# A change to a kernel

A Trainium2 kernel in raw Bass. Each change is traced through the code before it is run; then its result is given, and at the end why.

## The inputs

From the reference program:

~~~python
D_MODEL = 1024
BATCH = 1
SEQ = 256
DEPTH = 2
DEC_BATCH = 8
DEC_SEQ = 8
PAST_LEN = 1024
PAGE_SIZE = 128
N_EVEN = (DEPTH + 1) // 2
N_ODD = DEPTH // 2
D_A = D_MODEL // 2
DH_A = 64
H_A = D_A // DH_A
R_DECAY = 64
R_ICLR = 64
R_GATE = 128
A_PROJ = 3 * D_A + R_DECAY + R_ICLR + R_GATE
GN_EPS = 64e-5
D_B = D_MODEL // 2
H_B = 4
C_B = D_B // H_B
CHUNK = 128
D_C = D_MODEL // 2
H_C = 8
DH_C = D_C // H_C
CONV_W = 4
LRU_C = 8.0
D_D = D_MODEL // 2
H_D = 8
DH_D = D_D // H_D
DILATED = ((128, 1), (512, 4), (2048, 16))
WINDOW_MAX = 2048
ATT_BLOCK = 128
N_BUCKETS = 32
BUCKET_MAX_DIST = WINDOW_MAX
NEG_BIG = -1e30
N_GROUPS = 4
EXP_PER_GROUP = 4
N_EXPERTS = N_GROUPS * EXP_PER_GROUP
TOP_K_INNER = 2
D_EXPERT = 512
NORM_EPS = 1e-6
kernel_name = 'hybrid_rwkv7_gmlp_rglru_dilated_hmoe_step'
~~~

The reference program's inputs, by name, type and shape:

~~~text
x_prompt: float32 [1, 256, 1024]
x_sample: float32 [8, 8, 1024]
state_wkv: float32 [1, 8, 8, 64, 64]
state_shift: float32 [1, 8, 1792]
state_conv: float32 [1, 8, 3, 512]
state_rglru: float32 [1, 8, 512]
cache_k: float32 [1, 8, 1024, 8, 64]
cache_v: float32 [1, 8, 1024, 8, 64]
norm_mix: float32 [2, 1024]
norm_ffn: float32 [2, 1024]
norm_final: float32 [1024]
w_in_even: float32 [1, 1024, 2816]
w_out_even: float32 [1, 1024, 1024]
shift_mu: float32 [1, 1792]
decay_w0: float32 [1, 512]
decay_up: float32 [1, 64, 512]
iclr_a0: float32 [1, 512]
iclr_up: float32 [1, 64, 512]
gate_up: float32 [1, 128, 512]
key_k: float32 [1, 512]
key_a: float32 [1, 512]
bonus_r_k: float32 [1, 8, 64]
lnx_g: float32 [1, 512]
lnx_b: float32 [1, 512]
sgu_norm_g: float32 [1, 512]
sgu_norm_b: float32 [1, 512]
sgu_w: float32 [1, 4, 128, 128]
sgu_b: float32 [1, 4, 128]
w_in_odd: float32 [1, 1024, 2560]
w_out_odd: float32 [1, 1024, 1024]
conv_w: float32 [1, 4, 512]
conv_b: float32 [1, 512]
rgate_w: float32 [1, 8, 64, 64]
rgate_b: float32 [1, 512]
igate_w: float32 [1, 8, 64, 64]
igate_b: float32 [1, 512]
lru_lambda: float32 [1, 512]
rel_bias: float32 [32, 8]
router_group_w: float32 [2, 1024, 4]
router_group_b: float32 [2, 4]
router_expert_w: float32 [2, 1024, 16]
router_expert_b: float32 [2, 16]
exp_w_gate: float32 [2, 16, 1024, 512]
exp_w_up: float32 [2, 16, 1024, 512]
exp_w_down: float32 [2, 16, 512, 1024]
~~~

## The kernel

This version passes the check below. Parts that the changes do not touch are left out, as marked.

~~~python
from contextlib import ExitStack
import concourse.bass as bass
from concourse import mybir
F32 = mybir.dt.float32
F32R = mybir.dt.float32r
ALU = mybir.AluOpType
ACT = mybir.ActivationFunctionType
AX = mybir.AxisListType.X
P = 128
D = 1024
KT = D // P
TP = 256
NB, NS = 8, 8
TS = NB * NS
T = TP + TS
HT = 4
A_TILES = 14
NE = 16
# ... lines 19 to 24 left out
OLD_KEYS = FAR + NEAR
NEG = -1e30
IN0_CHUNKS, OUT_CHUNKS, IN1_CHUNKS, EXPERT_CHUNKS = 11, 4, 10, 6
MOE_CHUNKS = NE * EXPERT_CHUNKS
# ... lines 29 to 74 left out
def decoder_layers(nc, ins, outs, stop=None):
    with ExitStack() as ctx:
# ... lines 77 to 79 left out
        def S(name):
            if name not in made:
                made[name] = ctx.enter_context(nc.semaphore(name))
            return made[name]
        xt = sb("xt", [P, KT, T])
        h32 = sb("h32", [P, KT, T])
        h_hi = sb("h_hi", [P, KT, T], F32R)
        h_lo = sb("h_lo", [P, KT, T], F32R)
        raw = sb("raw", [P, RAW_RING, CHUNK_ELEMS])
        w_hi = sb("w_hi", [P, W_RING, CHUNK_ELEMS], F32R)
        w_lo = sb("w_lo", [P, W_RING, CHUNK_ELEMS], F32R)
        hid = sb("hid", [P, HT, T])
        hid_hi = sb("hid_hi", [P, HT, T], F32R)
        hid_lo = sb("hid_lo", [P, HT, T], F32R)
        consts = sb("consts", [P, NCONST])
        params = sb("params", [P, NPARAM])
        router = sb("router_sb", [P, 2, KT, 20])
        small = sb("small", [P, 380])
        ARENA = 22144
        ARENA_AT = 229344 - 4 * ARENA
        def overlay(name, at, shape, dt):
            return nc.alloc_sbuf_tensor_at(name, shape, dt, offset=ARENA_AT + 4 * at)
        arena = overlay("arena", 0, [P, ARENA], F32)
# ... lines 103 to 108 stand in the diff
            return consts[0:rows, at:at + n]
        def par(name, i):
            return params[:, PCOL[name][0] + i:PCOL[name][0] + i + 1]
        def par_over(name, n, inner):
            at = PCOL[name][0]
            return params[:, at:at + n].unsqueeze(2).broadcast_to((P, n, inner))
        def take(at, *shape, part=P):
            n = 1
            for s in shape:
                n *= s
            assert at + n <= ARENA, (at, n)
            v = arena[0:part, at:at + n]
            if len(shape) == 2:
                return v.rearrange("p (a b) -> p a b", a=shape[0])
            if len(shape) == 3:
                return v.rearrange("p (a b c) -> p a b c", a=shape[0], b=shape[1])
            if len(shape) == 4:
                return v.rearrange("p (a b c d) -> p a b c d", a=shape[0], b=shape[1], c=shape[2])
            return v
        ident, ones, head_ones = const("ident"), const("ones"), const("head_ones")
        lt = small[:, 0:60].rearrange("p (a b) -> p a b", a=3)
# ... lines 130 to 136 left out
        s_root, s_rstd = take(NE * T, T), take(NE * T + T, T)
        logits_ch = s_root[0:20, :]
        gates_ch = s_rstd[0:16, :]
        gate_all = take(0, NE * T)
# ... lines 141 to 179 left out
        def load_chunk(eng, c):
            if RAW_LAST[c] is not None:
                eng.wait_ge(S("w_lo_made"), RAW_LAST[c] + 1)
            eng.dma_start(raw_chunk(c), ins["stream"][c]).then_inc(S(f"raw_loaded{RAW_SLOT[c]}"), 16)
        def split_hi(eng, c):
# ... lines 185 to 189 left out
            eng.activation(hi_slot(W_SLOT[c]), raw_chunk(c), ACT.Copy).then_inc(S("w_hi_made"), 1)
        def split_lo(eng, c):
            if c >= STREAM:
                return
            eng.wait_ge(S("w_hi_made"), c + 1)
            eng.tensor_tensor(lo_slot(W_SLOT[c]), raw_chunk(c), hi_slot(W_SLOT[c]), ALU.subtract).then_inc(S("w_lo_made"), 1)
# ... lines 196 to 204 left out
        def norm_act(eng, i, split, ready=None, between=None):
# ... lines 206 to 212 left out
            eng.activation(s_root, ps[:, 0, 0:T], ACT.Sqrt, bias=eps_norm, scale=1.0 / D).then_inc(S("norm_root"), 1)
            if split:
                norm_split_hi(eng, i)
        def norm_split_hi(eng, i):
            for q in range(2):
                eng.wait_ge(S("norm_h"), KT * i + 4 * (q + 1))
                eng.activation(h_hi[:, 4 * q:4 * q + 4, :], h32[:, 4 * q:4 * q + 4, :], ACT.Copy).then_inc(S("norm_hi"), 1)
# ... lines 220 to 233 left out
        def norm_split_lo(eng, i):
            for q in range(2):
                eng.wait_ge(S("norm_hi"), 2 * i + q + 1)
                eng.tensor_tensor(h_lo[:, 4 * q:4 * q + 4, :], h32[:, 4 * q:4 * q + 4, :],
                                  h_hi[:, 4 * q:4 * q + 4, :], ALU.subtract).then_inc(S("norm_lo"), 1)
        def half_product(eng, bank, slot, m, x_hi, x_lo, k0, start, stop):
            hi, lo = (v(slot).rearrange("p (k n) -> p k n", k=4) for v in (hi_slot, lo_slot))
            cols = slice(P * m, P * m + P)
            for k in range(4):
                eng.matmul(ps[:, bank, 0:T], hi[:, k, cols], x_hi[:, k0 + k, :], start=(start and k == 0), stop=False)
                eng.matmul(ps[:, bank, 0:T], hi[:, k, cols], x_lo[:, k0 + k, :], start=False, stop=False)
                mm = eng.matmul(ps[:, bank, 0:T], lo[:, k, cols], x_hi[:, k0 + k, :], start=False, stop=(stop and k == 3))
            return mm
        def dense_products(eng, at):
# ... lines 248 to 258 left out
            def up(c, e, it=None):
                more = 0 if it is None else 2 * HT * it
                for half in range(2):
                    chunk_ready(c + half, it)
                    for m in range(HT):
                        if e % NE and half == 0:
# ... lines 265 to 267 left out
            def down(c, e, it=None):
                eng.wait_ge(S("hid_lo_made"), e + 1 + (0 if it is None else it))
                for half in range(2):
                    chunk_ready(c + half, it)
                    for m in range(HT):
                        if half and (e + 1) % NE:
                            eng.wait_ge(S("down_added"), 2 * HT * e + m + 1 + (0 if it is None else 2 * HT * it))
                        elif half:
                            eng.wait_ge(S("final_added"), KT * (e // NE) + m + 1)
                        mm = half_product(eng, 4 + m, (c - at + half) % 2, m, hid_hi, hid_lo, 0, True, True)
                        mm.then_inc(S("tile_done"), 1)
            return gate, up, down
        def moe_pe(eng, layer, at):
            ni, e0 = 1 + 2 * layer, NE * layer
# ... lines 282 to 316 left out
        def dense_pe(eng, layer, at):
            ni, e0 = 1 + 2 * layer, NE * layer
# ... lines 319 to 331 left out
            for e in range(NE):
# ... lines 333 to 336 left out
            eng.wait_ge(S("gate_rows"), 16 * layer + NE)
            with eng.Fori(0, NE - 1) as it:
# ... lines 339 to 341 left out
            down(at + MOE_CHUNKS - 2, e0 + NE - 1)
            for name, n in (("turned_route", 4), ("gathered", 8), ("hid_turned", NE), ("moved", 32)):
                eng.sem_inc(S(name), n)
        def moe_act(eng, layer, at, taken):
            ni, e0 = 1 + 2 * layer, NE * layer
# ... lines 347 to 356 left out
            def keep_tokens(n):
# ... lines 358 to 360 left out
                eng.activation(h_tok[0:b - a, i, 512 * half:512 * half + 512], ps[0:b - a, n % 4, :], ACT.Copy).then_inc(S("h_kept"), 1)
# ... lines 362 to 374 left out
        def dense_split_hi(eng, at, c, it=None):
# ... lines 376 to 378 left out
            eng.activation(hi_slot((c - at) % 2), raw_chunk(c), ACT.Copy).then_inc(S("w_hi_made"), 1)
        def dense_split_lo(eng, at, c, it=None):
            eng.wait_ge(S("w_hi_made"), c + 1 + (0 if it is None else EXPERT_CHUNKS * it))
            n = (c - at) % 2
            eng.tensor_tensor(lo_slot(n), raw_chunk(c), hi_slot(n), ALU.subtract).then_inc(S("w_lo_made"), 1)
        def dense_act(eng, layer, at):
            ni, e0 = 1 + 2 * layer, NE * layer
            norm_split_hi(eng, ni)
            def silu(e, it=None):
                if e:
                    eng.wait_ge(S("hid_lo_made"), e + (0 if it is None else it))
                for m in range(HT):
                    eng.wait_ge(S("tile_done"), tile(at + 1 if it is None else at + 5, m) + (0 if it is None else EXPERT_TILES * it))
                    eng.activation(hid[:, m, :], ps[:, m, 0:T], ACT.Silu).then_inc(S("silu_made"), 1)
                    if m % 2:
                        dense_split_hi(eng, at, (at + (2 if e == e0 else 6)) + m // 2, it)
            def hidden(e, it=None):
                eng.wait_ge(S("hid_made"), e + 1 + (0 if it is None else it))
                eng.activation(hid_hi[:, :, :], hid[:, :, :], ACT.Copy).then_inc(S("hid_hi_made"), 1)
            silu(e0)
            dense_split_hi(eng, at, at + 4)
            dense_split_hi(eng, at, at + 5)
            eng.wait_ge(S("gates_back"), layer + 1)
            eng.activation(gates_ch, ps[0:16, 0, 0:T], ACT.Copy).then_inc(S("gates_ch"), 1)
            for e in range(NE):
                eng.wait_ge(S("gate_bc"), 16 * layer + e + 1)
                eng.activation(gate_all[:, T * e:T * e + T], ps[:, 1 + e % 3, 0:T], ACT.Copy).then_inc(S("gate_rows"), 1)
            hidden(e0)
            with eng.Fori(0, NE - 1) as it:
                silu(e0 + 1, it)
# ... lines 409 to 415 stand in the diff
            split_lo(eng, at)
            split_lo(eng, at + 1)
            norm_dve(eng, ni, f"norm_ffn{layer}", False)
            def over(v, m):
                return v.broadcast_to((P, 3, m))
            eng.wait_ge(S("logits_tok"), layer + 1)
            eng.tensor_copy(lt[:, 0:2, :], ps[:, 5, 0:40].rearrange("p (a b) -> p a b", a=2)).then_inc(S("routed"), 1)
            eng.tensor_copy(lt[0:64, 2, :], ps[0:64, 5, 40:60]).then_inc(S("routed"), 1)
            eng.wait_ge(S("routed"), 2 * layer + 2)
            r = [rs[:, i, :].unsqueeze(2) for i in range(12)]
            first4 = const("first")[:, 0:4].unsqueeze(1).broadcast_to((P, 3, 4))
            first16 = const("first")[:, 4:20].unsqueeze(1).broadcast_to((P, 3, 16))
            lg, le = lt[:, :, 0:4], lt[:, :, 4:20]
            next_reads(eng, eng.tensor_reduce(r[0], lg, AX, ALU.max))
            next_reads(eng, eng.tensor_tensor(ra[:, :, 0:4], lg, over(r[0], 4), ALU.is_equal))
            next_reads(eng, eng.tensor_tensor(ra[:, :, 0:4], ra[:, :, 0:4], first4, ALU.mult))
            next_reads(eng, eng.tensor_reduce(r[1], ra[:, :, 0:4], AX, ALU.max))
            next_reads(eng, eng.tensor_tensor(ra[:, :, 0:4], ra[:, :, 0:4], over(r[1], 4), ALU.is_equal))
            eng.tensor_tensor(rb[:, :, 0:4], lg, over(r[0], 4), ALU.subtract).then_inc(S("group_shifted"), 1)
            for i in range(4):
                last = eng.tensor_copy(rc[:, :, 4 * i:4 * i + 4], ra[:, :, i:i + 1].broadcast_to((P, 3, 4)))
            next_reads(eng, last)
            next_reads(eng, eng.tensor_tensor(le, le, rc[:, :, 0:16], ALU.mult))
            next_reads(eng, eng.tensor_scalar(rc[:, :, 0:16], rc[:, :, 0:16], 1.0, -NEG, ALU.subtract, ALU.mult))
# ... lines 440 to 451 left out
            eng.tensor_tensor(r[6], r[3], r[2], ALU.subtract).then_inc(S("pair_shifted"), 1)
# ... lines 453 to 473 left out
        def dense_dve(eng, layer, at):
            ni, e0 = 1 + 2 * layer, NE * layer
# ... lines 476 to 482 left out
            def hidden(e, it=None):
# ... lines 484 to 486 left out
                eng.tensor_tensor(hid[:, :, :], hid[:, :, :], ps[:, 4:8, 0:T], ALU.mult).then_inc(S("hid_made"), 1)
                eng.wait_ge(S("hid_hi_made"), e + 1 + more)
                eng.tensor_tensor(hid_lo[:, :, :], hid[:, :, :], hid_hi[:, :, :], ALU.subtract).then_inc(S("hid_lo_made"), 1)
# ... lines 490 to 492 left out
                    more = 0 if it is None else 2 * HT * it
                    eng.wait_ge(S("tile_done"), tile(at + MOE_CHUNKS - 2 if it is None else at + 6, m) + (0 if it is None else EXPERT_TILES * it))
                    if e > e0 or it is not None:
                        v = 2 * HT * (e - 1) + m + 1
                        if v > 0:
                            eng.wait_ge(S("down_added"), v + more)
                    eng.tensor_tensor(xt[:, m, :], xt[:, m, :], ps[:, 4 + m % HT, 0:T], ALU.add).then_inc(S(done), 1)
                    if m % HT == HT - 1 and c is not None:
                        dense_split_lo(eng, at, c + m // HT, it)
            for c in range(2, 6):
                dense_split_lo(eng, at, at + c)
            eng.wait_ge(S("gate_rows"), 16 * layer + NE)
            gated(e0)
            hidden(e0)
            with eng.Fori(0, NE - 1) as it:
                dense_split_lo(eng, at, at + 6, it)
                dense_split_lo(eng, at, at + 7, it)
                gated(e0 + 1, it)
                add_down(e0, it, at + 8)
                dense_split_lo(eng, at, at + 10, it)
                dense_split_lo(eng, at, at + 11, it)
# ... lines 514 to 520 stand in the diff
            return eng.value_load(flag[0:1, 0:1], min_val=0, max_val=1)
        TOKEN_TILES = ((0, 128), (128, 256), (256, 320))
        flag = small[:, 378:379].bitcast(mybir.dt.int32)
        h_tok = take(0, 3, D)
# ... lines 525 to 533 stand in the diff
        GATE_BANK, UP_BANK, TURN_BANK, DOWN_BANK, MOVE_BANK = 0, 1, 2, 3, 5
        GATHER_BANKS = (7, 5)
        SCATTERED = ((), (0, 1, 2), (3, 4, 5), (6, 7))
        def expert_chunk(at, e):
            return at + (EXPERT_CHUNKS * e - 2 if e else 0)
        def sorted_pe(eng, layer, at):
            e0 = NE * layer
            def product(c, q, bank, between=None):
                xh, xl = x_hi[:, q % 2], x_lo[:, q % 2]
                for n in range(2):
                    eng.wait_ge(S("x_lo_made"), 2 * (4 * layer + q) + n + 1)
                    eng.wait_ge(S("w_lo_made"), c + n + 1)
                    hi, lo = (v(W_SLOT[c + n]).rearrange("p (k n) -> p k n", k=4) for v in (hi_slot, lo_slot))
                    out = ps[:, bank, :]
                    for k in range(4):
                        eng.matmul(out, xh[:, 4 * n + k, :], hi[:, k, :], start=(n == 0 and k == 0), stop=False)
                        eng.matmul(out, xh[:, 4 * n + k, :], lo[:, k, :], start=False, stop=False)
                        mm = eng.matmul(out, xl[:, 4 * n + k, :], hi[:, k, :], start=False, stop=(n == 1 and k == 3))
                    mm.then_inc(S("tile_done"), 4)
                    if n == 0 and between is not None:
                        between()
            def turn(e):
                eng.wait_ge(S("hid_made"), e0 + e + 1)
                if e0 + e:
                    eng.wait_ge(S("hid_lo_made"), e0 + e)
                for f in range(HT):
                    mm = eng.transpose(ps[:, TURN_BANK, P * f:P * f + P], h_tok_hid[:, P * f:P * f + P], ident)
                mm.then_inc(S("hid_turned"), 1)
            def down(c, e):
                eng.wait_ge(S("hid_lo_made"), e0 + e + 1)
                for n in range(2):
                    if e % 4 == 0 and 4 * layer + e // 4:
                        eng.wait_ge(S("y_kept"), 2 * (4 * layer + e // 4 - 1) + n + 1)
                    eng.wait_ge(S("w_lo_made"), c + n + 1)
                    hi, lo = (v(W_SLOT[c + n]).rearrange("p (k n) -> p k n", k=4) for v in (hi_slot, lo_slot))
                    out = ps[:, DOWN_BANK + n, :]
                    for k in range(HT):
                        eng.matmul(out, ht_hi[:, k, :], hi[:, k, :], start=(e % 4 == 0 and k == 0), stop=False)
                        eng.matmul(out, ht_hi[:, k, :], lo[:, k, :], start=False, stop=False)
                        mm = eng.matmul(out, ht_lo[:, k, :], hi[:, k, :], start=False, stop=(e % 4 == 3 and k == HT - 1))
                    mm.then_inc(S("tile_done"), 4)
            def gather(q):
                for half in range(2):
                    if q >= 2:
                        eng.wait_ge(S("down_added"), 2 * HT * e0 + 32 * (q - 2) + 4 * (6, 7)[half])
                    for k in range(4):
                        for i, (a, b) in enumerate(TOKEN_TILES):
                            mm = eng.matmul(ps[:, GATHER_BANKS[half], P * k:P * k + P], h_tok[0:b - a, i, 512 * half + P * k:512 * half + P * k + P],
                                            select[0:b - a, q, i, :], start=(i == 0), stop=(i == 2))
                    mm.then_inc(S("gathered"), 1)
            def scatter(q, ks):
                for k in ks:
                    eng.wait_ge(S("y_kept"), 2 * (4 * layer + q) + k // 4 + 1)
                    if k >= 3 and q == 3:
# ... lines 588 to 595 stand in the diff
                for i, (a, b) in enumerate(TOKEN_TILES):
                    mm = eng.matmul(ps[:, 1 + g, T:PG], select[0:b - a, g, i, :], gates_tok[0:b - a, i, :], start=(i == 0), stop=(i == 2))
                mm.then_inc(S("turned_route"), 1)
            eng.wait_ge(S("h_kept"), 6 * layer + 6)
            eng.wait_ge(S("select_made"), 4 * layer + 1)
            gather(0)
            for g in range(4):
                eng.wait_ge(S("select_made"), 4 * layer + g + 1)
                place_rows(g)
            for e in range(NE):
                q, i = e // 4, e % 4
                c = expert_chunk(at, e)
                if e0 + e:
                    eng.wait_ge(S("silu_made"), HT * (e0 + e))
                product(c, q, GATE_BANK, (lambda: turn(e - 1)) if e else None)
                if e:
                    down(c + 2, e - 1)
                if i == 3 and q < 3:
                    gather(q + 1)
                if e0 + e:
                    eng.wait_ge(S("hid_made"), e0 + e)
                if e == 0:
                    eng.wait_ge(S("route_kept"), 4 * layer + 4)
                product(c + (4 if e else 2), q, UP_BANK)
                if q and i < 3:
                    scatter(q - 1, SCATTERED[i + 1])
            turn(NE - 1)
            down(at + MOE_CHUNKS - 2, NE - 1)
            eng.wait_ge(S("down_added"), 2 * HT * e0 + 96)
            scatter(3, range(KT))
            for name, n in (("gates_back", 1), ("gate_bc", NE)):
                eng.sem_inc(S(name), n)
        def sorted_act(eng, layer, at):
            e0 = NE * layer
            def hid_split(e):
                eng.wait_ge(S("hid_turned"), e0 + e + 1)
                eng.activation(ht_hi, ps[:, TURN_BANK, :].rearrange("p (k n) -> p k n", k=HT), ACT.Copy).then_inc(S("hid_hi_made"), 1)
            def y_keep(q, half):
                c = expert_chunk(at, 4 * q + 4) + 2 if q < 3 else at + MOE_CHUNKS - 2
# ... lines 635 to 641 stand in the diff
                   .then_inc(S("x_hi_made"), 1)
            x_split(0, 0)
# ... lines 644 to 650 stand in the diff
                q, i = e // 4, e % 4
                c = expert_chunk(at, e)
                if e:
                    hid_split(e - 1)
                last = at + MOE_CHUNKS
                todo = [n for n in range(c + 4, c + (10 if e else 8)) if n < last]
                for n in todo[0:1]:
                    split_hi(eng, n)
                eng.wait_ge(S("tile_done"), tiles_through(c + 1))
                eng.activation(h_tok_hid, ps[:, GATE_BANK, :], ACT.Silu).then_inc(S("silu_made"), HT)
                for n in todo[1:3]:
                    split_hi(eng, n)
                if q and i == 0:
                    y_keep(q - 1, 0)
                    y_keep(q - 1, 1)
                for n in todo[3:4]:
                    split_hi(eng, n)
                if q < 3 and i == 3:
                    x_split(q + 1, 0)
                    x_split(q + 1, 1)
                for n in todo[4:]:
                    split_hi(eng, n)
            hid_split(NE - 1)
            y_keep(3, 0)
            y_keep(3, 1)
            for name, n in (("norm_hi", 2), ("gates_ch", 1), ("gate_rows", NE)):
                eng.sem_inc(S(name), n)
        def sorted_dve(eng, layer, at):
            e0 = NE * layer
            def hid_split(e):
                eng.wait_ge(S("hid_hi_made"), e0 + e + 1)
                eng.tensor_tensor(ht_lo, ps[:, TURN_BANK, :].rearrange("p (k n) -> p k n", k=HT), ht_hi, ALU.subtract).then_inc(S("hid_lo_made"), 1)
            def add(q, ks):
                for k in ks:
                    eng.wait_ge(S("moved"), 32 * layer + 8 * q + k + 1)
                    mm = eng.tensor_tensor(xt[:, k, :], xt[:, k, :], ps[:, MOVE_BANK + k % 3, 0:T], ALU.add)
                    if q < 3:
                        mm.then_inc(S("down_added"), 4)
                    else:
                        mm.then_inc(S("final_added"), 1)
            def x_split(q, half):
                eng.wait_ge(S("x_hi_made"), 2 * (4 * layer + q) + half + 1)
# ... lines 693 to 698 stand in the diff
                last.then_inc(S("select_made"), 1)
            x_split(0, 0)
            x_split(0, 1)
            split_lo(eng, at + 2)
            split_lo(eng, at + 3)
            for e in range(NE):
                q, i = e // 4, e % 4
                c = expert_chunk(at, e)
                if e:
                    hid_split(e - 1)
                if q:
# ... lines 710 to 729 stand in the diff
            eng.sem_inc(S("gated"), NE)
        def project_pe(eng, n, at, chunks, free=None):
            for i in range(2 * chunks):
                c = at + i // 2
                if i % 2 == 0:
                    eng.wait_ge(S("w_lo_made"), c + 1)
                if i >= 8:
                    eng.wait_ge(S(f"{n}_taken"), i - 7)
                mm = tile_product(eng, i % 8, W_SLOT[c], i % 2, h_hi, h_lo)
                mm.then_inc(S("tile_done"), 1)
        def out_proj_act(eng, at):
            for c in range(OUT_CHUNKS):
                split_hi(eng, at + c)
        def out_proj_dve(eng, n, at):
            split_lo(eng, at)
            split_lo(eng, at + 1)
            for i in range(KT):
                eng.wait_ge(S("tile_done"), tile(at, i))
                eng.tensor_tensor(xt[:, i, :], xt[:, i, :], ps[:, i, 0:T], ALU.add).then_inc(S(f"{n}_taken"), 1)
                if i in (1, 3):
                    split_lo(eng, at + 2 + i // 2)
# ... lines 751 to 758 left out
        def mix0_act(eng):
# ... lines 760 to 765 left out
            for i in range(2 * IN0_CHUNKS):
                eng.wait_ge(S("tile_done"), tile(AT_IN0, i))
                if i < A_TILES:
# ... lines 769 to 775 left out
                    eng.activation(a, pa, ACT.Copy)
                    eng.activation(b, pb, ACT.Copy).then_inc(S("in0_taken"), 1)
                    v = p_ring[:, i % 4, 257:329].rearrange("p (b s) -> p b s", b=NB)
                    eng.activation(v[:, :, 0:1], shift0[:, i, :].unsqueeze(2), ACT.Copy).then_inc(S("ring_filled"), 1)
# ... lines 780 to 796 left out
            for i in range(3):
                eng.wait_ge(S("vn_turned"), i + 1)
                n = P if i < 2 else TS
                eng.activation(vn_tok[0:n, i, :], ps[0:n, 2 + i, :], ACT.Copy).then_inc(S("vn_tok_made"), 1)
            eng.wait_ge(S("gmlp_made"), HT)
            eng.activation(h_hi[:, 4:8, :], gu, ACT.Copy).then_inc(S("y_hi"), 1)
# ... lines 803 to 818 left out
            eng.activation(h_hi[:, 0:4, :], s1, ACT.Copy).then_inc(S("y_hi"), 1)
        def mix0_dve(eng):
# ... lines 821 to 826 left out
            split_lo(eng, AT_IN0)
            split_lo(eng, AT_IN0 + 1)
            for i in range(A_TILES):
# ... lines 830 to 833 left out
                now, before, to = ring_parts(i, 0), ring_parts(i, 1), prompt_sample(xs[:, i, :])
                eng.tensor_tensor(d[0], before[0], now[0], ALU.subtract)
                eng.tensor_tensor(d[1], before[1], now[1], ALU.subtract).then_inc(S("shift_diff"), 1)
                eng.wait_ge(S("shift_diff"), i + 1)
                eng.scalar_tensor_tensor(to[0], d[0], par("shift_mu", i), now[0], ALU.mult, ALU.add)
                eng.scalar_tensor_tensor(to[1], d[1], par("shift_mu", i), now[1], ALU.mult, ALU.add).then_inc(S("shift_mixed"), 1)
                if i % 2 and i // 2 + 2 < IN0_CHUNKS:
                    split_lo(eng, AT_IN0 + i // 2 + 2)
            for c in range(A_TILES // 2 + 2, IN0_CHUNKS):
                split_lo(eng, AT_IN0 + c)
# ... lines 844 to 851 left out
            eng.tensor_tensor(s1, s2, s1, ALU.subtract).then_inc(S("mix0_vector"), 1)
# ... lines 853 to 855 left out
            next_reads(eng, eng.tensor_tensor(gv, gv, g_rstd.unsqueeze(1).broadcast_to((P, HT, T)), ALU.subtract))
# ... lines 857 to 859 left out
            for j in range(HT):
                last = eng.scalar_tensor_tensor(gv[:, j, :], gv[:, j, :], par("sgu_g", j), g_rstd, ALU.mult, ALU.mult)
# ... lines 862 to 871 left out
            eng.wait_ge(S("y_hi"), 1)
            eng.tensor_tensor(h_lo[:, 4:8, :], gu, h_hi[:, 4:8, :], ALU.subtract).then_inc(S("y_lo"), 1)
# ... lines 874 to 881 left out
            for j in range(HT):
                last = eng.tensor_scalar(s3[:, j, :], s4[:, j, :], 1.0, par("key_a", j), ALU.subtract, ALU.mult)
# ... lines 884 to 914 left out
            eng.wait_ge(S("y_hi"), 2)
            eng.tensor_tensor(h_lo[:, 0:4, :], s1, h_hi[:, 0:4, :], ALU.subtract).then_inc(S("y_lo"), 1)
        sq_gv = take(G0 + 6144, HT, T)
        def mix0_pe(eng):
# ... lines 919 to 956 left out
            eng.wait_ge(S("y_lo"), 1)
# ... lines 958 to 968 left out
            eng.wait_ge(S("y_lo"), 2)
# ... lines 970 to 973 left out
        def half(bank, par, n=64):
            return ps[:, bank + par, 0:HT * n].rearrange("p (j t) -> p j t", j=HT)
        def wkv_group_pe(eng, g):
            rows = P if g < 2 else 64
# ... lines 978 to 997 left out
            a, b = C * parts(g)[0][0], C * parts(g)[0][0] + rows
            for bank, v in ((6, V_T), (7, s4)):
                for j in range(HT):
                    mm = eng.transpose(ps[0:rows, bank, P * j:P * j + P], v[:, j, a:b], ident)
# ... lines 1002 to 1008 left out
            for j in range(HT):
                mm = eng.transpose(ps[0:rows, 2, P * j:P * j + P], K_T[:, j, a:b], ident)
# ... lines 1011 to 1081 left out
        def wkv_group_act(eng, g):
            rows = P if g < 2 else 64
            for i, (bank, to) in enumerate(((6, v_tok), (7, b_tok), (2, k_tok))):
                eng.wait_ge(S("turned"), 3 * g + i + 1)
                eng.activation(to[0:rows, :, :].rearrange("p h v -> p (h v)"), ps[0:rows, bank, :], ACT.Copy).then_inc(S("tok_kept"), 1)
        def wkv_group_dve(eng, g):
            rows = P if g < 2 else 64
            n = 3 if g < 2 else 0
            base = SOLVES[g]
            mask = const("mask_prompt" if g < 2 else "mask_sample", rows)
            over = lambda m, k: m.unsqueeze(1).broadcast_to((rows, HT, k))
# ... lines 1093 to 1097 left out
            sl = lambda v: v[0:rows, :, :]
            q4 = lambda v, par: v[0:rows, HT * par:HT * par + HT, :]
            eng.wait_ge(S("gram"), 3 * g + 1)
            for par in range(2):
                eng.tensor_tensor(q4(gb_m, par), half(0, par, 128)[0:rows], over(mask, 128), ALU.mult).then_inc(S("gram_kept"), 1)
            eng.wait_ge(S("gram_kept"), 4 * g + 2)
            d8 = const("diag8", rows).unsqueeze(1).broadcast_to((rows, 8, 64))
            eye = const("eye64", rows).unsqueeze(1).broadcast_to((rows, 8, 64))
            next_reads(eng, eng.tensor_tensor(sl(dd), gb_m[0:rows, :, 0:64], d8, ALU.mult))
            eng.wait_ge(S("gram"), 3 * g + 2)
            for par in range(2):
                eng.tensor_tensor(q4(ee, par), half(4, par)[0:rows], over(const("low8", rows), 64), ALU.mult)
                for low, name in ((lo16, "low16"), (lo32, "low32"), (lo64, "low64"))[:n]:
                    eng.tensor_tensor(q4(low, par), half(4, par)[0:rows], over(const(name, rows), 64), ALU.mult)
            eng.tensor_tensor(sl(pp), sl(dd), eye, ALU.add).then_inc(S("diag_made"), 1)
            eng.wait_ge(S("gram"), 3 * g + 3)
            for par in range(2):
                eng.tensor_tensor(q4(gk_m, par), half(2, par, 128)[0:rows], over(mask, 128), ALU.mult).then_inc(S("gram_kept"), 1)
            eng.wait_ge(S("gram_kept"), 4 * g + 4)
            next_reads(eng, eng.tensor_tensor(sl(qq), sl(ee), eye, ALU.add))
            def take2(to, bank, add=None):
                for par in range(2):
                    if add is None:
                        last = eng.tensor_copy(q4(to, par), half(bank, par)[0:rows])
                    else:
                        last = eng.tensor_tensor(q4(to, par), q4(to, par), half(bank, par)[0:rows], ALU.add)
# ... lines 1124 to 1150 left out
            for c, o in parts(g):
                r = slice(o, o + 64)
# ... lines 1153 to 1163 left out
                for par in range(2):
                    src = half(0, par)[r] if g < 2 else ps[r, 2, :].rearrange("p (j w t) -> p j w t", j=HT, w=2)[:, :, par, :]
                    last = eng.tensor_tensor(ee[r, HT * par:HT * par + HT, :], dd[r, HT * par:HT * par + HT, :], src, ALU.add)
# ... lines 1167 to 1223 left out
        bias_p, bias_s = take(13952, 8, 384), take(17024, OLD_KEYS + 4 * TS)
        lru_w = take(18304, 2, HT, P)
        conv0, lru0 = take(19328, HT, NB, 3), take(19424, HT, NB)
        count_p, count_s = take(19456, 384), take(19840, OLD_KEYS + 4 * TS)
# ... lines 1228 to 1248 left out
        def load_kv(eng, n):
# ... lines 1250 to 1253 left out
            eng.dma_start(kv[:, n % KV_RING, 0:n_floats], ins[f"{what}_{('far', 'near')[half]}"][b]).then_inc(S(f"kv_loaded{n % KV_RING}"), 16)
# ... lines 1255 to 1262 left out
        def mix1_act(eng):
# ... lines 1264 to 1273 left out
            for i in range(2 * IN1_CHUNKS):
# ... lines 1275 to 1278 left out
                elif i < 8:
                    a, b = xe_parts(j, 0)
                    pa, pb = prompt_sample(src)
                    eng.activation(a, pa, ACT.Copy)
                    eng.activation(b, pb, ACT.Copy).then_inc(S("in1_taken"), 1)
                elif i < 12:
                    eng.activation(q1[:, j, :], src, ACT.Copy, scale=0.125).then_inc(S("in1_taken"), 1)
                else:
                    eng.activation((k1 if i < 16 else v1)[:, j, :], src, ACT.Copy).then_inc(S("in1_taken"), 1)
# ... lines 1288 to 1301 left out
            eng.activation(h_hi[:, 0:4, :], gy, ACT.Copy).then_inc(S("y_hi"), 1)
            eng.wait_ge(S("y_lo"), 3)
            for i in range(3):
                n = P if i < 2 else TS
                eng.wait_ge(S("v1_turned"), i + 1)
                eng.activation(v1_tok[0:n, i, :], ps[0:n, 5 + i, :], ACT.Copy).then_inc(S("v1_tok_made"), 1)
# ... lines 1308 to 1313 left out
            def prompt_turned(h):
                eng.wait_ge(S("p_turned"), h + 1)
                eng.activation(pt_p[h % 2], ps[:, 2 + h % 2, 0:384], ACT.Copy).then_inc(S("p_tok_made"), 1)
# ... lines 1317 to 1326 left out
            def sample_turned(p):
                r = p % 2
                for n, (a, b, rows) in enumerate(((0, 2, P), (2, 6, P), (6, 7, 64))):
                    eng.wait_ge(S("s_turned"), 3 * p + n + 1)
                    eng.activation(pt_s[0:rows, r, a:b, :].rearrange("p a b -> p (a b)"), ps[0:rows, 6 + n % 2, 0:P * (b - a)], ACT.Copy)\
# ... lines 1332 to 1338 left out
            eng.activation(h_hi[:, 4:8, :], q1, ACT.Copy).then_inc(S("y_hi"), 1)
        def mix1_dve(eng):
# ... lines 1341 to 1345 left out
            split_lo(eng, AT_IN1)
            split_lo(eng, AT_IN1 + 1)
# ... lines 1348 to 1358 left out
            next_reads(eng, eng.tensor_scalar(lam[:, 4, :], lam[:, 2, :], 1.0, None, ALU.subtract))
            next_reads(eng, eng.tensor_tensor(lam[:, 4, :], lam[:, 1, :], lam[:, 4, :], ALU.subtract))
# ... lines 1361 to 1367 left out
            split_lo(eng, AT_IN1 + 2)
            split_lo(eng, AT_IN1 + 3)
            split_lo(eng, AT_IN1 + 4)
            for j in range(HT):
                eng.wait_ge(S("in1_taken"), 4 + j + 1)
                eng.wait_ge(S("mix1_vector"), MIX1_VECTOR["xe_lead"])
                to = prompt_sample(xc[:, j, :])
                for tap in range(4):
                    src = xe_parts(j, 3 - tap)
                    for n in range(2):
                        if tap == 0:
                            last = eng.tensor_scalar(to[n], src[n], par("conv_w", j), par("conv_b", j), ALU.mult, ALU.add)
                        else:
                            last = eng.scalar_tensor_tensor(to[n], src[n], par("conv_w", HT * tap + j), to[n], ALU.mult, ALU.add)
                    next_reads(eng, last)
                if j % 2:
                    split_lo(eng, AT_IN1 + 5 + j // 2)
# ... lines 1385 to 1389 left out
            for c in range(7, IN1_CHUNKS):
                split_lo(eng, AT_IN1 + c)
# ... lines 1392 to 1414 left out
            eng.wait_ge(S("y_hi"), 3)
            eng.tensor_tensor(h_lo[:, 0:4, :], gy, h_hi[:, 0:4, :], ALU.subtract).then_inc(S("y_lo"), 1)
            eng.wait_ge(S("y_lo"), 3)
# ... lines 1418 to 1421 left out
            def prompt_max(h):
# ... lines 1423 to 1426 left out
                next_reads(eng, eng.tensor_tensor(score_p[:, r, :], ps[:, r, 0:384], bias_p[:, h, :], ALU.add))
# ... lines 1428 to 1445 left out
            def sample_queries(p):
# ... lines 1447 to 1449 left out
                for bb in range(2):
                    a = TP + NS * (2 * p + bb)
                    last = eng.tensor_tensor(qx[:, r, bb, :, :].rearrange("p j (h q) -> p j h q", h=8),
# ... lines 1453 to 1456 left out
            def sample_max(p):
# ... lines 1458 to 1461 left out
                eng.tensor_tensor(score_s[:, r, 0:FAR], ps[:, 0, 0:FAR], bias_s[:, 0:FAR], ALU.add)
                eng.tensor_tensor(score_s[:, r, FAR:OLD_KEYS], ps[:, 1, :], bias_s[:, FAR:OLD_KEYS], ALU.add)
                last = eng.tensor_tensor(score_s[:, r, OLD_KEYS:OLD_KEYS + TS], ps[:, 2, 0:TS],
                                         bias_s[:, OLD_KEYS + TS * p:OLD_KEYS + TS * p + TS], ALU.add)
# ... lines 1466 to 1489 left out
            eng.wait_ge(S("y_hi"), 4)
            eng.tensor_tensor(h_lo[:, 4:8, :], q1, h_hi[:, 4:8, :], ALU.subtract).then_inc(S("y_lo"), 1)
        def mix1_pe(eng):
# ... lines 1493 to 1549 left out
            def sample_values(p):
                r = p % 2
                eng.wait_ge(S("s_exp"), p + 1)
                for n, (a, b, rows) in enumerate(((0, 2, P), (2, 6, P), (6, 7, 64))):
                    if 3 * p + n >= 2:
                        eng.wait_ge(S("s_tok_made"), 3 * p + (0, 0, 1)[n])
                    for i in range(a, b):
                        mm = eng.transpose(ps[0:rows, 6 + n % 2, P * (i - a):P * (i - a) + P], score_s[:, r, P * i:P * i + rows], ident)
# ... lines 1558 to 1584 left out
            eng.wait_ge(S("y_lo"), 3)
            eng.wait_ge(S("y_lo"), 4)
            project_pe(eng, "out1", AT_OUT1, OUT_CHUNKS)
        def mix1_pool(eng):
            eng.wait_ge(S("bias_loaded"), 64)
            for h in range(8):
                eng.tensor_tensor(bias_p[:, h, :], bias_p[:, h, :], count_p, ALU.add)
            eng.tensor_tensor(bias_s, bias_s, count_s, ALU.add).then_inc(S("biases_made"), 1)
        @block.sync
        def _(eng):
            eng.dma_start(xt[:, :, :], ins["x"]).then_inc(S("x_loaded"), 16)
            for to, name in ((consts[:, :], "consts"), (params[:, :], "params"), (router[:, :, :, :], "router"),
                             (shift0, "shift0"), (lora, "lora"), (sw, "sgu_w"), (sw8, "sgu_w8")):
                eng.dma_start(to, ins[name]).then_inc(S("small_loaded"), 16)
            eng.dma_start(sbias, ins["sgu_bias"].broadcast_to((P, HT, T))).then_inc(S("small_loaded"), 16)
            for c in range(RAW_RING):
                load_chunk(eng, c)
            eng.dma_start(swkv, ins["wkv0"]).then_inc(S("wkv0_loaded"), 16)
            for c in range(RAW_RING, AT_MOE0 + RAW_RING):
                load_chunk(eng, c)
            eng.wait_ge(S("out0_taken"), 1)
            eng.wait_ge(S("states_stored"), 32)
            for c in range(AT_MOE0 + RAW_RING, AT_IN1 + RAW_RING):
                load_chunk(eng, c)
            eng.wait_ge(S("tile_done"), tiles_through(AT_IN1 - 1))
# ... lines 1610 to 1619 stand in the diff
                load_kv(eng, n)
            for c in range(AT_OUT1 + RAW_RING, AT_MOE1 + RAW_RING):
                load_chunk(eng, c)
            eng.wait_ge(S("out1_taken"), 1)
            for c in range(AT_MOE1 + RAW_RING, STREAM):
                load_chunk(eng, c)
            for q in range(2):
                eng.wait_ge(S("norm_h"), 4 * KT + 4 * q + 4)
                eng.dma_start(outs["y"][:, 4 * q:4 * q + 4, :], h32[:, 4 * q:4 * q + 4, :]).then_inc(S("y_stored"), 16)
            eng.wait_ge(S("y_stored"), 32)
        @block.scalar
        def _(eng):
            mix0_act(eng)
            out_proj_act(eng, AT_OUT0)
            moe_act(eng, 0, AT_MOE0, "out0_taken")
            mix1_act(eng)
            out_proj_act(eng, AT_OUT1)
            moe_act(eng, 1, AT_MOE1, "out1_taken")
            norm_act(eng, 4, False, ("final_added", KT))
        @block.vector
        def _(eng):
# ... lines 1641 to 1719 left out
def lay_out(inputs):
# ... lines 1721 to 1725 left out
    x = np.concatenate([g["x_prompt"].reshape(TP, D), g["x_sample"].reshape(TS, D)], 0)
# ... lines 1727 to 1736 left out
    for layer, at in enumerate((AT_MOE0, AT_MOE1)):
        for e in range(NE):
# ... lines 1739 to 1742 left out
            d = at + MOE_CHUNKS - 2 if e == NE - 1 else at + EXPERT_CHUNKS * (e + 1)
# ... lines 1744 to 1783 left out
    a["bias_prompt"] = np.concatenate([full[:, :, 0, :P], full[:, :, 1]], 2)
    m = multiplicity(q - k).reshape(2, P, TP).transpose(1, 0, 2)
    a["count_prompt"] = np.concatenate([m[:, 0, :P], m[:, 1]], 1)
# ... lines 1787 to 1791 left out
    a["bias_sample"] = rel[bucket(np.maximum(dist, 0)), head]
    own = np.concatenate([np.arange(TS)[None] // NS == 2 * p + (r // 64)[:, None] for p in range(4)], 1)
    a["count_sample"] = multiplicity(np.where(np.concatenate([np.ones((P, OLD_KEYS), bool), own], 1), dist, -1))
    for name, rows in (("far", far), ("near", old[FAR:])):
        n = len(rows)
        a[f"k_{name}"] = g["cache_k"][0][:, rows].reshape(NB, n, HT, 2, 64).transpose(0, 3, 4, 2, 1).reshape(NB, P, HT * n)
        a[f"v_{name}"] = g["cache_v"][0][:, rows].reshape(NB, n // P, P, 512).transpose(0, 2, 1, 3).reshape(NB, P, n // P * 512)
# ... lines 1799 to 1801 left out
def gather(o):
    rows = lambda v: v.transpose(2, 1, 0).reshape(v.shape[2], -1)
    y, k, v = rows(o["y"]), rows(o["key"]), rows(o["value"])
    shift, lru = rows(o["shift"]), rows(o["lru"])
    conv = rows(o["conv"])
    wkv_p = o["wkv_p"].reshape(2, 64, HT, 64).transpose(2, 0, 3, 1).reshape(1, 1, 8, 64, 64)
    wkv_s = o["wkv_s"].reshape(2, 64, HT, NB, 64).transpose(3, 2, 0, 4, 1).reshape(1, NB, 8, 64, 64)
    return (y[None, :TP], y[TP:].reshape(NB, NS, D), wkv_p, shift[None, :1], conv[None, None, :3], lru[None, :1],
            k[:TP].reshape(1, 1, TP, 8, 64), v[:TP].reshape(1, 1, TP, 8, 64),
            wkv_s, shift[None, 1:], rows(o["chunk_v"]).reshape(1, NB, NS, 512), conv[3:].reshape(1, NB, 3, 512),
            lru[None, 1:], k[TP:].reshape(1, NB, NS, 8, 64), v[TP:].reshape(1, NB, NS, 8, 64))
def kernel(**inputs):
# ... lines 1814 to 1818 left out
    ins = {n[3:]: nc.dram_tensor(n, v.shape, F32, kind="ExternalInput").ap() for n, v in arrays.items()}
    outs = {n: nc.dram_tensor(f"out_{n}", s, F32, kind="ExternalOutput").ap() for n, s in OUTS.items()}
    decoder_layers(nc, ins, outs)
    r = run_bass_kernel_spmd(nc, [arrays], core_ids=[0])
    return tuple(np.ascontiguousarray(v) for v in gather({n: r.results[0][f"out_{n}"] for n in OUTS}))
~~~

## The check

Each version is built for the chip and then run in the instruction-level simulator with its race detector on. The run must end, and the outputs must be finite and agree with the reference within bounds. A version can fail by a data race, a semaphore race, a deadlock, NaN or inf, wrong values, a read of memory that it has not written, or a refusal by the build. The simulator fills memory that was never written with NaN and refuses most reads of bytes that still belong to an earlier tile.

## Change 1, to the kernel above

~~~diff
--- before.py
+++ after.py
@@ -103,6 +103,7 @@
         hi_more = overlay("hi_more", 5760, [P, MOE_W_RING - W_RING, CHUNK_ELEMS], F32R)
         lo_more = overlay("lo_more", 9856, [P, MOE_W_RING - W_RING, CHUNK_ELEMS], F32R)
         raw_more = overlay("raw_more", 13952, [P, MOE_RAW_RING - RAW_RING, CHUNK_ELEMS], F32)
+        y_parts = overlay("y_parts", 20096, [P, 2, D], F32R)
         ps = ctx.enter_context(nc.psum_tensor("ps", [P, 8, 512], F32))
         def const(name, rows=P):
             at, n = CCOL[name]
@@ -409,7 +410,7 @@
                 for c in range(8, 12):
                     dense_split_hi(eng, at, at + c, it)
                 hidden(e0 + 1, it)
-            for name, n in (("route_kept", 4), ("x_hi_made", 8), ("y_kept", 8)):
+            for name, n in (("route_kept", 4), ("x_hi_made", 8), ("y_hi_kept", 8)):
                 eng.sem_inc(S(name), n)
         def moe_dve(eng, layer, at):
             ni, e0 = 1 + 2 * layer, NE * layer
@@ -514,7 +515,7 @@
                 hidden(e0 + 1, it)
             add_down(e0 + NE - 1)
             eng.sem_inc(S("down_added"), KT)
-            for name, n in (("select_made", 4), ("x_lo_made", 8)):
+            for name, n in (("select_made", 4), ("x_lo_made", 8), ("y_kept", 8)):
                 eng.sem_inc(S(name), n)
         def read_flag(eng, layer):
             eng.wait_ge(S("flag_made"), layer + 1)
@@ -525,9 +526,10 @@
         select = take(3072, 4, 3, P)
         places = take(4608, P)
         h32_flat = h32[:, :, :].rearrange("p a b -> p (a b)")
-        y32 = h32_flat[:, 0:D]
         PG = T + NE
-        placed_rows = h32_flat[:, D:D + 4 * PG]
+        slot_gates = h32_flat[:, 0:4 * NE].rearrange("p (g e) -> p g e", g=4)
+        y_hi, y_lo = y_parts[:, 0, :], y_parts[:, 1, :]
+        slot_rows = [(hid_hi if g < 2 else hid_lo)[:, :, :].rearrange("p a b -> p (a b)")[:, 512 + T * (g % 2):512 + T * (g % 2) + T] for g in range(4)]
         x_hi, x_lo = (v[:, :, :].rearrange("p a b -> p (a b)")[:, 0:2 * D].rearrange("p (r k n) -> p r k n", r=2, k=KT) for v in (h_hi, h_lo))
         h_tok_hid = hid[:, :, :].rearrange("p a b -> p (a b)")[:, 0:512]
         ht_hi, ht_lo = (v[:, :, :].rearrange("p a b -> p (a b)")[:, 0:512].rearrange("p (k n) -> p k n", k=HT) for v in (hid_hi, hid_lo))
@@ -588,8 +590,9 @@
                         eng.wait_ge(S("final_added"), KT * layer + k - 2)
                     elif k >= 3:
                         eng.wait_ge(S("down_added"), 2 * HT * e0 + 32 * q + 4 * (k - 2))
-                    rows = h32_flat[:, D + PG * q:D + PG * q + T]
-                    eng.matmul(ps[:, MOVE_BANK + k % 3, 0:T], y32[:, P * k:P * k + P], rows, start=True, stop=True).then_inc(S("moved"), 1)
+                    out = ps[:, MOVE_BANK + k % 3, 0:T]
+                    eng.matmul(out, y_hi[:, P * k:P * k + P], slot_rows[q], start=True, stop=False)
+                    eng.matmul(out, y_lo[:, P * k:P * k + P], slot_rows[q], start=False, stop=True).then_inc(S("moved"), 1)
             def place_rows(g):
                 for i, (a, b) in enumerate(TOKEN_TILES):
                     eng.transpose(ps[:, 1 + g, a:b], select[0:b - a, g, i, :], ident[0:b - a, 0:b - a])
@@ -635,7 +638,7 @@
                 eng.wait_ge(S("tile_done"), tiles_through(c + half))
                 if q and half == 0:
                     eng.wait_ge(S("moved"), 32 * layer + 8 * q)
-                eng.activation(y32[:, 512 * half:512 * half + 512], ps[:, DOWN_BANK + half, :], ACT.Copy).then_inc(S("y_kept"), 1)
+                eng.activation(y_hi[:, 512 * half:512 * half + 512], ps[:, DOWN_BANK + half, :], ACT.Copy).then_inc(S("y_hi_kept"), 1)
             def x_split(q, half):
                 eng.wait_ge(S("gathered"), 2 * (4 * layer + q) + half + 1)
                 eng.activation(x_hi[:, q % 2, 4 * half:4 * half + 4, :], ps[:, GATHER_BANKS[half], :].rearrange("p (k n) -> p k n", k=4), ACT.Copy)\
@@ -644,7 +647,8 @@
             x_split(0, 1)
             for g in range(4):
                 eng.wait_ge(S("turned_route"), 4 * layer + g + 1)
-                eng.activation(h32_flat[:, D + PG * g:D + PG * g + PG], ps[:, 1 + g, 0:PG], ACT.Copy).then_inc(S("route_kept"), 1)
+                eng.activation(slot_rows[g], ps[:, 1 + g, 0:T], ACT.Copy)
+                eng.activation(slot_gates[:, g, :], ps[:, 1 + g, T:PG], ACT.Copy).then_inc(S("route_kept"), 1)
             split_hi(eng, at + 2)
             split_hi(eng, at + 3)
             for e in range(NE):
@@ -693,6 +697,10 @@
                 k = slice(4 * half, 4 * half + 4)
                 eng.tensor_tensor(x_lo[:, q % 2, k, :], ps[:, GATHER_BANKS[half], :].rearrange("p (k n) -> p k n", k=4), x_hi[:, q % 2, k, :],
                                   ALU.subtract).then_inc(S("x_lo_made"), 1)
+            def y_keep_lo(q, half):
+                eng.wait_ge(S("y_hi_kept"), 2 * (4 * layer + q) + half + 1)
+                cols = slice(512 * half, 512 * half + 512)
+                eng.tensor_tensor(y_lo[:, cols], ps[:, DOWN_BANK + half, :], y_hi[:, cols], ALU.subtract).then_inc(S("y_kept"), 1)
             for g in range(4):
                 for i, (a, b) in enumerate(TOKEN_TILES):
                     last = eng.tensor_scalar(select[0:b - a, g, i, :], places[0:b - a, :], rb[0:b - a, i, 4 + g:5 + g], None, ALU.is_equal)
@@ -710,20 +718,26 @@
                     add(q - 1, SCATTERED[i])
                 last = at + MOE_CHUNKS
                 todo = [n for n in range(c + 4, c + (10 if e else 8)) if n < last]
-                for n in todo[0:4]:
+                for n in todo[0:3]:
+                    split_lo(eng, n)
+                if q and i == 0:
+                    y_keep_lo(q - 1, 0)
+                    y_keep_lo(q - 1, 1)
+                for n in todo[3:4]:
                     split_lo(eng, n)
                 if q < 3 and i == 3:
                     x_split(q + 1, 0)
                     x_split(q + 1, 1)
                 for n in todo[4:5]:
                     split_lo(eng, n)
-                g = D + PG * q + T + e
                 eng.wait_ge(S("silu_made"), HT * (e0 + e + 1))
                 eng.wait_ge(S("tile_done"), tiles_through(c + (5 if e else 3)))
-                eng.scalar_tensor_tensor(h_tok_hid, h_tok_hid, h32_flat[:, g:g + 1], ps[:, UP_BANK, :], ALU.mult, ALU.mult).then_inc(S("hid_made"), 1)
+                eng.scalar_tensor_tensor(h_tok_hid, h_tok_hid, slot_gates[:, q, e:e + 1], ps[:, UP_BANK, :], ALU.mult, ALU.mult).then_inc(S("hid_made"), 1)
                 for n in todo[5:]:
                     split_lo(eng, n)
             hid_split(NE - 1)
+            y_keep_lo(3, 0)
+            y_keep_lo(3, 1)
             add(3, range(KT))
             eng.sem_inc(S("down_added"), 32)
             eng.sem_inc(S("norm_lo"), 2)
@@ -1610,10 +1624,13 @@
             eng.wait_ge(S("w_lo_made"), AT_IN1)
             for to, name in ((lru_w, "lru_gates"), (conv0, "conv0"), (lru0, "lru0")):
                 eng.dma_start(to, ins[name]).then_inc(S("lru_loaded"), 16)
-            for to, name in ((bias_p, "bias_prompt"), (bias_s, "bias_sample"), (count_p, "count_prompt"), (count_s, "count_sample")):
+            for to, name in ((bias_p, "bias_prompt"), (bias_s, "bias_sample")):
                 eng.dma_start(to, ins[name]).then_inc(S("bias_loaded"), 16)
             for n in range(KV_RING):
                 load_kv(eng, n)
+            eng.wait_ge(S("moved"), 32)
+            for to, name in ((count_p, "count_prompt"), (count_s, "count_sample")):
+                eng.dma_start(to, ins[name]).then_inc(S("bias_loaded"), 16)
             for c in range(AT_IN1 + RAW_RING, AT_OUT1 + RAW_RING):
                 load_chunk(eng, c)
             for n in range(KV_RING, len(KV_UNITS)):
~~~

### Trace

1. Hunks in order.
 - `y_parts`: a new F32R overlay, [P, 2, 1024], at arena word 20096.
 - Dense ACT: its tail `sem_inc` names `y_hi_kept` instead of `y_kept`.
 - Dense DVE: its tail adds 8 to `y_kept`.
 - Names: `y32` and `placed_rows` go. `slot_gates` (h32 words 0:64), `y_hi`/`y_lo` and `slot_rows` (in hid_hi/hid_lo from word 512) come.
 - `scatter`: two matmuls instead of one, into banks 5 to 7.
 - `y_keep` (ACT): writes `y_hi`, increments `y_hi_kept`.
 - Route keeping (ACT): two activations per group.
 - `y_keep_lo` (DVE): new, reads banks 3 and 4, increments `y_kept`.
 - DVE loop: todo[0:4] becomes 0:3, `y_keep_lo`, 3:4. The gate scalar is now `slot_gates[:, q, e:e + 1]`.
 - Sync: the two `count_*` loads move behind `wait_ge(S("moved"), 32)`.

2. Space. 20096 + 2·1024 = 22144, exactly `ARENA`. `slot_rows` spans words 512:832 and 832:1152 of 1280 words, clear of `ht_hi`/`ht_lo` at 0:512. `hi_more` to `lo_more` is 4096 words, and a chunk is 4·512 = 2048 words. `raw_more` from 13952 would reach 20096 with three chunks; the ring constants are left out, but the chosen address fits that. It closes, with no growth outside the arena.

3. Does `y_parts` meet a mix1 load? `count_s` starts at 19840. Score blocks (0,2), (2,6), (6,7) give OLD_KEYS = 768, so `count_s` is 1024 words and ends at 20864, inside `y_parts`. Its load now waits for `moved` at 32. In sorted layer 0, `moved` rises by one per k over four groups, 32 in all, each from the second matmul. PE matmuls complete in order, so both reads precede it. The writes precede those reads through `y_hi_kept`, then `y_kept`. In the dense layer PE adds 32 at its tail, and dense never touches `y_parts`. `count_p` (19456:19840) moves along harmlessly.

4. Is the prefetch of `kv` still issued before that wait a danger? The allocation of `kv` is left out. `lru_w`, the biases and the counts hold words 13952 to 20864 almost without gaps. The tail 20864:22144 is 1280 words, while a kv unit is up to HT·512 = 2048. So `kv` does not fit in the `y_parts` tail.

5. Can the sync wait deadlock? Before it, sync has issued all chunks through AT_IN1 + RAW_RING − 1. Layer 0 needs only chunks below AT_IN1, so `moved` reaches 32 without more loads. `bias_loaded` still totals 64 and mix1_pool waits for 64, so the split order cannot satisfy it early.

6. `y_hi` and `y_lo` reuse. For group q, ACT waits `moved` at 32·layer + 8·q before half 0; at q=1 that is 8, meaning scatter(0) k=0..7 is complete. DVE writes `y_lo` only after `y_hi_kept`, hence after that same `moved`. For q=0 of layer 1 the earlier readers are layer 0's, a whole mixer earlier. Scatter waits `y_kept` at 2(4·layer+q)+k//4+1, incremented by DVE after reading `y_hi`, so both parts exist. k=3 takes half 0, k=4 takes half 1, matching the 512-column halves.

7. Banks 3 and 4. ACT reads bank 3 and increments on completion; DVE then reads bank 3 while ACT may read bank 4. These are different banks. PE's next group start waits `y_kept` 2(4·layer+e//4−1)+n+1, which now follows the DVE read, so neither reader overlaps the PE write. Could down n=1 write bank 3? It writes DOWN_BANK + 1, so no.

8. DVE order at e=4, c = at+22. ACT: split_hi(c+4), silu, split_hi(c+5), split_hi(c+6), y_keep(0, both), split_hi(c+7). DVE: split_lo(c+4..c+6), y_keep_lo(0, both), split_lo(c+7). The orders agree. y_keep needs down(c+2, 3), which needs `hid_lo_made` for expert 3, issued by DVE first in this trip, and w_lo of c+2, c+3 from the previous trip. PE then does up with c+4, c+5, already split, and scatter(0, (0,1,2)) on `y_kept`, which does not depend on PE's up. `hid_made` for e=4 comes afterwards. At e=8, ACT waits `moved` 8, met at the end of e=6. At e=5, down(4) waits `y_kept` 1 and 2, already given at e=4.

9. Last trip: DVE hid_split(15), y_keep_lo(3,·), add(3). ACT: hid_split(15), y_keep(3,·), with `moved` 24 met by scatter(2) at e=14. PE: turn(15), down(15), then `down_added` 96 from the adds of q<3, then scatter(3). add(3, k) feeds `final_added`, which scatter's k≥3 waits for. No cycle appears.

10. Route rows. `place_rows` fills all T columns of bank 1+g and the gate columns T:T+16. ACT copies the rows first without an increment, then the gates with `route_kept`. The skill's PSUM page calls the ScalarE queue strict FIFO, and the signal is attached to the second copy, behind the first. PE waits `route_kept` 4·layer+4 at e=0. DVE reads slot_gates only after `silu_made`, which ACT issues later. Column e of group q is the old D+PG·q+T+e, so the index is right.

11. `slot_gates` overwrites h32 words 0:64 earlier than `y32` did. Are the transposes and logits reading h32 finished? PE waits `h_kept` 6·layer+6 before gathering and placing, so those reads precede `turned_route`. The next norm's writes to h32 are by DVE, after its own gate reads.

12. Operands. Both scatter matmul inputs are F32R, stationary 128 columns, moving 320, output within one bank. start/stop are True/False then False/True on adjacent instructions, with nothing between to clear the has_written bits. `y_keep_lo` has a single PSUM input. Selector rows are 0 or 1, exact after rounding; y_hi + y_lo restores y closely.

13. Semaphores. `y_kept` is raised by DVE only in both branches, and `y_hi_kept` by ACT only. Each adds 8 per layer, 2·4 in the sorted branch, so layer 1 values 9 to 16 line up after either branch.

14. Remaining doubt: mix0 and mix1 scratch at words 20864:22144, and the stores out of it, are in left-out lines. For layer 0, `states_stored` 32 precedes the chunks that y_keep depends on. An early mix1 scratch write there by ACT would race with scatter(3), but no printed line shows one.

15. Weighing: no fault follows from the printed lines. The riskiest access is the `count_s` load over `y_parts`, closed by `eng.wait_ge(S("moved"), 32)`. Next is the bank 3/4 second reader, closed by moving the `y_kept` increment to DVE. The forecast is a pass, with a data race on unseen scratch as the main alternative.

Verdict before the run: it passes the check (chance of passing: 79 in 100).

### Result

The version passed the check. It also gave the right result on a Trainium2 chip.

## Why change 1 passed

A near version failed with a data race:

~~~text
RaceCondition: Single-core race (core 0)
WRITE(arena_49) without proper synchronization with prior op READ(y_parts_53) which is DVE instruction #560, but this WRITE is only synchronized with DVE instructions through #559. The current op is SDMA packets on HWDGE queue of SP (qSPDynamicHW) engines 0,1,2,3,4,5,6,7,8,9,10,11,12,13,14,15 (#130 on engine 0).
Prior Instruction I-3203 : DVE TensorTensor wait:S[y_hi_kept]>=7 out=[dt.float32r@y_parts_53_set+1024:[[2048, 128], [1, 512]]] in=[dt.float32@ps_set+1536:[[4096, 128], [1, 512]], dt.float32r@y_parts_53_set:[[2048, 128], [1, 512]]] op=AluOpType.subtract  update:S[y_kept]++1
[cut]
~~~

From that version to this one:

~~~diff
--- before.py
+++ after.py
@@ -1625,8 +1625,11 @@
             for to, name in ((lru_w, "lru_gates"), (conv0, "conv0"), (lru0, "lru0")):
                 eng.dma_start(to, ins[name]).then_inc(S("lru_loaded"), 16)
-            for to, name in ((bias_p, "bias_prompt"), (bias_s, "bias_sample"), (count_p, "count_prompt"), (count_s, "count_sample")):
+            for to, name in ((bias_p, "bias_prompt"), (bias_s, "bias_sample")):
                 eng.dma_start(to, ins[name]).then_inc(S("bias_loaded"), 16)
             for n in range(KV_RING):
                 load_kv(eng, n)
+            eng.wait_ge(S("moved"), 32)
+            for to, name in ((count_p, "count_prompt"), (count_s, "count_sample")):
+                eng.dma_start(to, ins[name]).then_inc(S("bias_loaded"), 16)
             for c in range(AT_IN1 + RAW_RING, AT_OUT1 + RAW_RING):
                 load_chunk(eng, c)
~~~

The weakest place is the arena overlap. `y_parts` covers words 20096 to 22144, and `count_s` starts at 19840 with 768 + 256 = 1024 words, so it ends at 20864, inside `y_hi`. Earlier, `y32` lay in `h32`, which this load does not touch.

In the near version all four bias and count loads followed `eng.wait_ge(S("tile_done"), tiles_through(AT_IN1 - 1))` and `eng.wait_ge(S("w_lo_made"), AT_IN1)`. Neither covers the last `y_keep_lo`, which follows the last `down` matmuls. The message names that reader: `wait:S[y_hi_kept]>=7` is 2·3 + 0 + 1, hence `y_keep_lo(3, 0)` in layer 0, reading `y_hi`. The write was ordered only through DVE #559, one short of #560. The message says only `arena_49`; the load is likely `count_s`, the only one of the four to reach `y_parts`.

Here `eng.wait_ge(S("moved"), 32)` stands before the `count_*` loads. The 32nd `moved` is attached to the second matmul of `scatter(3, ...)`, which waited for `y_kept` and so for both DVE reads. The skill's PSUM page states that matmuls complete in program order, which covers the PE reads. The ordering rule comes from the message and that page.

The trace in hindsight. Step 3 decided it: it placed `count_s` at 19840 to 20864 inside `y_parts` and closed the overlap with `moved` at 32; step 6 supplied the DVE read before `y_kept`. The `y_kept` and `y_hi_kept` counts in step 13, the trip values in steps 8 and 9, and the 96 for `down_added` recount the same. Step 4 judged `kv` without its allocation, step 2 inferred the ring size from an address, and step 14 rested on left-out mixer scratch. The simulator's pass and the right chip result show no failure from these in the runs made.

To carry over. When a buffer moves into an overlaid arena, compare its word range with every later load into that arena, and check that the load waits for the buffer's last reader on each engine, not only for the matmuls that fed it.
